# A change to a kernel

A Trainium2 kernel in Tile. Each change is traced through the code before it is run; then its result is given, and at the end why.

## The inputs

From the reference program:

~~~python
D_MODEL = 1024
BATCH = 1
SEQ = 512
DEPTH = 1
CHUNK = 64
Q_BLOCK = 128
N_HEADS_A = 4
HEAD_DIM_A = 128
D_QK_A = 2 * N_HEADS_A * HEAD_DIM_A
D_V_A = 2 * N_HEADS_A * HEAD_DIM_A
D_CONV = D_MODEL
CONV_WIDTH = 3
N_BUCKETS = 32
MAX_DISTANCE = 128
N_GROUPS = 4
EXPERTS_PER_GROUP = 8
N_EXPERTS = N_GROUPS * EXPERTS_PER_GROUP
TOP_K = 2
D_EXPERT = 512
MOE_BLOCK = 512
LN_EPS = 1e-5
RMS_EPS = 1e-6
DEEPNORM_ALPHA = (2.0 * DEPTH) ** 0.25
DEEPNORM_BETA = (8.0 * DEPTH) ** -0.25
N_IN = 2 * D_QK_A + D_V_A + 3 * D_CONV + 2 * D_MODEL
SPLITS = (D_QK_A, 2 * D_QK_A, 2 * D_QK_A + D_V_A,
          2 * D_QK_A + D_V_A + D_CONV, 2 * D_QK_A + D_V_A + 2 * D_CONV,
          2 * D_QK_A + D_V_A + 3 * D_CONV, 2 * D_QK_A + D_V_A + 3 * D_CONV + D_MODEL)
kernel_name = 'hybrid_diffattn_shortconv_hiermoe_deepnorm'
~~~

The reference program's inputs, by name, type and shape:

~~~text
x: float32 [1, 512, 1024]
ln_in_g: float32 [1024]
ln_in_b: float32 [1024]
w_in: float32 [1, 1024, 8192]
b_gate: float32 [1, 2, 1024]
lambda_q: float32 [1, 2, 128]
lambda_k: float32 [1, 2, 128]
subln_g: float32 [1, 256]
rel_bias: float32 [32, 4]
conv_w: float32 [1, 3, 1, 1024]
w_a_proj: float32 [1, 1024, 1024]
w_b_proj: float32 [1, 1024, 1024]
w_o: float32 [1, 1024, 1024]
ln1_g: float32 [1, 1024]
ln1_b: float32 [1, 1024]
w_group: float32 [1, 1024, 4]
b_group: float32 [1, 4]
w_sub: float32 [1, 4, 1024, 8]
b_sub: float32 [1, 4, 8]
w_gate_e: float32 [1, 32, 1024, 512]
w_up_e: float32 [1, 32, 1024, 512]
w_down_e: float32 [1, 32, 512, 1024]
ln2_g: float32 [1, 1024]
ln2_b: float32 [1, 1024]
~~~

## The kernel

This version passes the check below. Parts that the changes do not touch are left out, as marked.

~~~python
from contextlib import ExitStack
import numpy as np
import concourse.bass as bass
import concourse.tile as tile
from concourse import mybir
from concourse._compat import with_exitstack
from concourse.masks import make_identity
F32 = mybir.dt.float32
F32R = mybir.dt.float32r
BF = mybir.dt.bfloat16
I32 = mybir.dt.int32
AF = mybir.ActivationFunctionType
OP = mybir.AluOpType
AX = mybir.AxisListType
PE, ACT, DVE = mybir.EngineType.PE, mybir.EngineType.Activation, mybir.EngineType.DVE
PSUM = bass.MemoryType.PSUM
DRAM = bass.MemoryType.DRAM
S, D = 512, 1024
NT = S // 128
KC = D // 128
H = 4
NE, DE = 32, 512
ALPHA = 2.0 ** 0.25
LAM_INIT = 0.8 - 0.6
SCALE = 128.0 ** -0.5
NEG = -1e30
# ... lines 27 to 32 stand in the diff
    ctx.enter_context(tc.manual_schedule())
    pages = ctx.enter_context(tc.tile_pool(name="pages", bufs=NPAGE))
    small = ctx.enter_context(tc.tile_pool(name="small", bufs=1))
    dram = ctx.enter_context(tc.tile_pool(name="dram", bufs=1, space=DRAM))
    mix = ExitStack()
    work = mix.enter_context(tc.tile_pool(name="work", bufs=2))
    def page(name, shape=(128, 2048), dt=F32):
        return pages.tile(list(shape), dt, name=name, tag="pg")
    class Late:
        def __init__(self, name, dt):
            self.name, self.dt, self.pages = name, dt, {}
        def at(self, k):
# ... lines 45 to 48 left out
    def rows_of(w):
        return w.rearrange("(k p) c -> p k c", p=128)
# ... lines 51 to 55 left out
        nc.vector.tensor_scalar(v, src, scale, eps, op0=OP.mult, op1=OP.add)
# ... lines 57 to 72 left out
        while gens and (until is None or until in gens):
            gens = [g for g in gens if next(g, "end") != "end"]
        return gens
    HALF = (slice(0, 512), slice(512, 1024))
    def norm_stats(t):
        st = work.tile([128, 4, 6], F32, name="ln_st")
# ... lines 79 to 92 left out
        steps = norm_steps(st)
        mv, rs = next(steps)
        for _ in range(lead):
# ... lines 96 to 103 left out
    early = mix.enter_context(tc.tile_pool(name="early", bufs=1))
    relb = early.tile([32, H], F32, name="relb")
    setup = page("setup")
    onehot = setup[0:32, 0:640]
# ... lines 108 to 116 left out
    ident = small.tile([128, 128], F32, name="ident")
    make_identity(nc, ident)
    ones = small.tile([128, 128], F32, name="ones")
    nc.gpsimd.memset(ones, 1.0)
    class Unit:
        def __init__(self, src, name):
            self.src, self.name = src, name
        def load(self):
            self.raw = page("raw_" + self.name, (128, KC, 256))
            nc.sync.dma_start(self.raw, self.src)
# ... lines 127 to 139 left out
    wa, wb, wo = rows_of(a["w_a_proj"][0]), rows_of(a["w_b_proj"][0]), rows_of(a["w_o"][0])
# ... lines 141 to 148 left out
    for j in range(4):
        units.append(Unit(wo[:, :, 256 * j:256 * j + 256], f"wo{j}"))
    NU = len(units)
    state = {"load": 0, "split": 0}
    def prep(load_to, split_to, *engs):
        while state["load"] < min(load_to, NU):
            units[state["load"]].load()
            state["load"] += 1
        while state["split"] < min(split_to, NU):
            units[state["split"]].split(*engs)
# ... lines 159 to 185 stand in the diff
    ps_mm = mix.enter_context(tc.tile_pool(name="ps_mm", bufs=3, space=PSUM))
    ps_lg = mix.enter_context(tc.tile_pool(name="ps_lg", bufs=2, space=PSUM))
    ps_tp = mix.enter_context(tc.tile_pool(name="ps_tp", bufs=2, space=PSUM))
    ps_pv = mix.enter_context(tc.tile_pool(name="ps_pv", bufs=1, space=PSUM))
    for j in range(3):
        units[j].load()
        nc.sync.dma_start(u(j + 1), x_rows[j + 1])
    state["load"] = 3
    UTH = [page(f"uth{i}", (128, 4, S), F32R) for i in range(2)]
# ... lines 195 to 199 left out
            ps = ps_tp.tile([128, 512], F32, name="tp")
# ... lines 201 to 208 left out
    def tok_group(unit, lh, ll, tt, dst):
        ps = ps_mm.tile([128, 512], F32, name="mm")
        o = ps[:, 0:256]
        sl = slice(tt * 128, (tt + 1) * 128)
# ... lines 213 to 231 left out
        steps = norm_steps(norm_stats(u(tt)))
# ... lines 233 to 240 left out
            ps = ps_lg.tile([128, 512], F32, name="lg")
# ... lines 242 to 309 left out
    ps = ps_tp.tile([128, 512], F32, name="tp")
# ... lines 311 to 314 left out
    ps = ps_tp.tile([128, 512], F32, name="tp")
    nc.tensor.matmul(ps[:, 0:1], ones[0:1, :], lam2[:, 3:4])
    nc.vector.tensor_copy(nlam, ps[:, 0:1])
    ps = ps_tp.tile([128, 512], F32, name="tp")
# ... lines 319 to 329 left out
        lg = [ps_lg.tile([128, 512], F32, name="lg") for _ in range(2)]
        sm = work.tile([128, 8], F32, name="sm", bufs=6)
# ... lines 332 to 349 left out
        ps = ps_tp.tile([128, 512], F32, name="tp")
        for kt in range(qb + 1):
            nc.tensor.transpose(ps[:, kt * 128:(kt + 1) * 128], P[:, 0, kt * 128:(kt + 1) * 128], ident)
        pt = att.tile([128, 512], F32, name="pt")
# ... lines 354 to 366 left out
        ps = ps_tp.tile([128, 512], F32, name="tp")
        sl = slice(qb * 128, (qb + 1) * 128)
# ... lines 369 to 396 left out
        ps = ps_mm.tile([128, 512], F32, name="mm")
        sl = slice(c * 128, (c + 1) * 128)
# ... lines 399 to 405 left out
    for tt in range(NT):
# ... lines 407 to 411 left out
    for tt in range(NT):
# ... lines 413 to 418 left out
        for kind in range(2):
# ... lines 420 to 443 left out
    while behind.run or behind.todo:
        behind.step()
    if dump:
        for i in range(2):
            dump("oth", OTH.pages[i].rearrange("p t c -> p (t c)").bitcast(F32), i)
    for j in range(4):
        for c in range(2):
            k = 2 * j + c
            col_group(units[ui], c, oth, otl, lambda o: nc.vector.tensor_mul(m(k), o, m(k)))
# ... lines 453 to 460 stand in the diff
                   allow_small_or_imprecise_dtypes=True)
    tri = early.tile([128, 128], BF, name="tri")
    onesb = early.tile([128, 128], BF, name="onesb")
# ... lines 464 to 492 stand in the diff
        def after_cc(c, o):
            nc.scalar.copy(T[:, c], o)
        def after_ch(c, o):
            k = 2 * j + c
            z, y = T[:, c], T[:, 2 + c]
            tap = lambda i: pcol[:, 16 + 8 * i + k:17 + 8 * i + k]
            nc.vector.tensor_mul(z, o, z)
            nc.scalar.activation(y, z, AF.Identity, scale=tap(2))
            nc.vector.scalar_tensor_tensor(y[:, 1:], z[:, :S - 1], tap(1), y[:, 1:],
# ... lines 502 to 547 left out
    def o_group(j, tt):
        dst = u(tt)[:, j * 256:(j + 1) * 256]
# ... lines 550 to 555 left out
    rows, gates = {}, {}
    def turn_x(tt):
        if tt % 2 == 0:
            XH.append(page(f"xh{tt}", (128, 2, D), F32R))
            XL.append(page(f"xl{tt}", (128, 2, D), F32R))
        x2 = u(tt)
        xt = att.tile([128, KC, 128], F32, name="xt", tag="p", bufs=3)
        for i in range(2):
            ps = ps_tp.tile([128, 512], F32, name="tp")
            for k in range(4):
                nc.tensor.transpose(ps[:, k * 128:(k + 1) * 128],
                                    x2[:, (i * 4 + k) * 128:(i * 4 + k + 1) * 128], ident)
            nc.scalar.copy(xt[:, 4 * i:4 * i + 4], ps.rearrange("p (k t) -> p k t", k=4))
# ... lines 569 to 576 stand in the diff
        ps = ps_pv.tile([128, 256], F32, name="pv")
        for k in range(KC):
            nc.tensor.matmul(ps[:, 0:36], xt[:, k, :], wr[:, k, :], start=(k == 0), stop=(k == KC - 1))
        rows[tt] = ps[:, 0:36]
    grouped = lambda ap: ap.rearrange("p (g s) -> p g s", g=4)
    def gate_steps(tt):
        L = work.tile([128, 36], F32, name="L", bufs=1)
        nc.vector.tensor_add(L, rows.pop(tt), rbias)
        yield
        w = work.tile([128, 16], F32, name="rw")
        col = lambda i: w[:, i:i + 1]
        t4 = work.tile([128, 4], F32, name="t4", bufs=1)
        no = work.tile([128, 4], F32, name="no", bufs=1)
        ms = work.tile([128, NE], F32, name="ms", bufs=1)
        ky = work.tile([128, NE], F32, name="ky", bufs=1)
        oh = [work.tile([128, NE], F32, name=f"oh{i}") for i in range(2)]
# ... lines 593 to 599 left out
        nc.vector.reduce_max(col(3), no, axis=AX.X)
# ... lines 601 to 605 left out
        for i in range(2):
# ... lines 607 to 614 left out
            if i == 0:
                nc.vector.scalar_tensor_tensor(ms, oh[0], 3 * NEG, ms, op0=OP.mult, op1=OP.add)
                yield
        nc.vector.tensor_add(MEM[:, tt, :], oh[0], oh[1])
        nc.vector.tensor_sub(col(8), col(5), col(4))
    def rank(tt):
        mem = MEM[:, tt, :]
        rk = ps_tp.tile([128, 512], F32, name="tp")
        for i in range(tt):
            nc.tensor.matmul(rk[:, 0:NE], onesb, MEM[:, i, :], start=(i == 0), stop=False)
# ... lines 625 to 634 stand in the diff
    def weight_steps(tt):
        w, oh = gates.pop(tt)
        col = lambda i: w[:, i:i + 1]
        g = experts.view(G[:, tt, :])
        nc.vector.scalar_tensor_tensor(col(10), col(9), 1.0, col(2), op0=OP.add, op1=OP.mult)
        yield
        nc.vector.reciprocal(col(11), col(10))
        yield
        nc.vector.tensor_mul(col(12), col(11), col(9))
        nc.vector.tensor_scalar(g, grouped(oh[0]), col(11), None, op0=OP.mult)
# ... lines 645 to 685 stand in the diff
        for j in range(4):
            if tt == 0 and j < 2:
                prep(NU, NU - 1 + j, nc.gpsimd)
# ... lines 689 to 780 stand in the diff
                nc.tensor.matmul(o, part(XH, tt)[:, sl], S_[:, tt], start=(tt == 0), stop=False)
# ... lines 782 to 1090 stand in the diff
    nb = work.tile([128, NT], F32, name="nb2", bufs=1)
    def sums(tt):
        banks[tt] = last_banks[2 * tt:2 * tt + 2]
        for h, ps in zip(HALF, banks[tt]):
            nc.tensor.matmul(ps, ident, u(tt)[:, h], start=True, stop=False)
# ... lines 1096 to 1105 stand in the diff
        yield
    def halves_on_vector(tt):
        return HALF if tt == NT - 1 else HALF[1:]
    def centre(tt):
        for h in halves_on_vector(tt):
            nc.vector.scalar_tensor_tensor(u(tt)[:, h], banks[tt][h.start // 512], mv[:, tt, 0:1], gb_2[:, 0, h],
                                           op0=OP.subtract, op1=OP.mult)
            yield
    def send(tt, h, eng=nc.sync):
# ... lines 1115 to 1140 left out
        for _ in range(4):
# ... lines 1142 to 1174 left out
~~~

## The check

Each version is built for the chip and then run in the instruction-level simulator with its race detector on. The run must end, and the outputs must be finite and agree with the reference within bounds. A version can fail by a data race, a semaphore race, a deadlock, NaN or inf, wrong values, a read of memory that it has not written, or a refusal by the build. The simulator fills memory that was never written with NaN and refuses most reads of bytes that still belong to an earlier tile. Tile gives a tile its slot at its first write; tiles of one tag take their slots in the order in which the code first writes them, while other ready work may be reordered; a deadlock over slots is found when the kernel is built. The race detector takes semaphore waits and drains, with what follows from them, as order. Queue order serves between TensorE's matmuls and transposes, except in the row-tile case below; on another engine it does not order a compute instruction's write after an earlier compute instruction's read, whatever the distance. It also counts as data races, when nothing orders them, two engines on one PSUM bank and 32-partition quadrant, reads included; two matmuls from different row tiles of one tiling mode into one bank and quadrant; and two Pool instructions in which different Q7 cores both read or both write the same 16 partitions, the cores being counted from each operand's start partition. A wait on an engine's compute instruction covers its earlier compute instructions. Most reads of SBUF or PSUM bytes last written under another tensor's name are refused, padding included.

## Change 1, to the kernel above

~~~diff
--- before.py
+++ after.py
@@ -27,6 +27,8 @@
 NPAGE = 22
 NDIFF = 640
 EARLY = 2
+NP = NE // 2
+AHEAD = 14
 @with_exitstack
 def block(ctx: ExitStack, tc, a, out, dump=None, stop=None):
     nc = tc.nc
@@ -159,27 +161,26 @@
             state["split"] += 1
     class Experts:
         def __init__(self):
-            self.free, self.next, self.tiles = 0, 0, {e: [] for e in range(NE)}
-            up = lambda n: a[n][0].rearrange("e (k p) f -> e p k f", p=128)
-            self.g, self.u, self.d = up("w_gate_e"), up("w_up_e"), up("w_down_e")
-            self.order = [(0, i) for i in range(4)]
-            for e in range(NE):
-                self.order += [(e + 1, i) for i in range(4) if e + 1 < NE] + [(e, 4), (e, 5)]
+            self.free, self.next, self.tiles = 0, 0, {}
+            two = "(h g s) (p k) f -> s h p g k f"
+            self.g, self.u = (a[n][0].rearrange(two, h=2, g=2, k=KC) for n in ("w_gate_e", "w_up_e"))
+            self.d = a["w_down_e"][0].rearrange("(h g s) (j p) c -> s h p j g c", h=2, g=2, p=128)
+            self.order = [(i, kind, n) for i in range(NP)
+                          for kind, n in [(c, n) for n in range(4) for c in "gu"] + [("d", n) for n in range(4)]]
         def load(self, more=0):
             self.free += more
-            while self.free and self.next < 6 * NE:
-                e, i = self.order[self.next]
-                if i < 4:
-                    t = page(f"we{e}_{i}", (128, 2, 2, DE))
-                    nc.sync.dma_start(t[:, :, 0], self.g[self.id(e), :, 2 * i:2 * i + 2])
-                    nc.sync.dma_start(t[:, :, 1], self.u[self.id(e), :, 2 * i:2 * i + 2])
+            while self.free and self.next < len(self.order):
+                i, kind, n = self.order[self.next]
+                src = getattr(self, kind)[i // 2, i % 2]
+                if kind == "d":
+                    t = page(f"w{kind}{i}_{n}", (128, 2, D))
+                    nc.sync.dma_start(t, src[:, n])
                 else:
-                    t = page(f"we{e}_{i}", (128, 2, D))
-                    nc.sync.dma_start(t, self.d[self.id(e), :, 2 * i - 8:2 * i - 6])
-                self.tiles[e].append(t)
+                    t = page(f"w{kind}{i}_{n}", (128, 2, 2, DE))
+                    nc.sync.dma_start(t, src[:, :, 2 * n:2 * n + 2])
+                self.tiles[i, kind, n] = t
                 self.next += 1
                 self.free -= 1
-        id = staticmethod(lambda e: e % 4 * 8 + e // 4)
         view = staticmethod(lambda ap: ap.rearrange("p (s g) -> p g s", g=4))
     experts = Experts()
     att = mix.enter_context(tc.tile_pool(name="att", bufs=2))
@@ -453,8 +454,8 @@
             if c == 0:
                 prep(ui + 3, ui + 2)
         ui += 1
-    iota1 = small.tile([128, 64], F32, name="iota1")
-    nc.gpsimd.iota(iota1, pattern=[[1, 64]], base=1, channel_multiplier=0,
+    iota1 = small.tile([128, 128], F32, name="iota1")
+    nc.gpsimd.iota(iota1, pattern=[[1, 128]], base=1, channel_multiplier=0,
                    allow_small_or_imprecise_dtypes=True)
     desc = small.tile([128, NE], F32, name="desc")
     nc.gpsimd.iota(desc, pattern=[[-1, NE]], base=NE, channel_multiplier=0,
@@ -464,29 +465,25 @@
     nc.gpsimd.memset(onesb, 1.0)
     nc.gpsimd.affine_select(out=tri, in_=onesb, pattern=[[1, 128]], compare_op=OP.is_gt, fill=0.0,
                             base=0, channel_multiplier=-1)
-    row = small.tile([128, 4], F32, name="row")
-    nc.gpsimd.iota(row[:, 0:1], pattern=[[0, 1]], base=0, channel_multiplier=1,
+    row1 = small.tile([128, 1], F32, name="row1")
+    nc.gpsimd.iota(row1, pattern=[[0, 1]], base=1, channel_multiplier=1,
                    allow_small_or_imprecise_dtypes=True)
-    slotc = small.tile([128, 4], F32, name="slotc")
-    slotd = small.tile([128, 4], F32, name="slotd")
-    for t, n in ((slotc, 4), (slotd, 2)):
-        for c in range(n):
-            r = t[:, c:c + 1]
-            nc.gpsimd.tensor_scalar(r, row[:, 0:1], 1.0 - 32 * c, None, op0=OP.add)
-            nc.gpsimd.tensor_scalar(row[:, 1:2], r, 1.0, 128.0, op0=OP.is_lt, op1=OP.mult)
-            nc.gpsimd.tensor_add(r, r, row[:, 1:2])
-            if n == 2:
-                nc.gpsimd.tensor_scalar(row[:, 1:2], r, 65.0, -64.0, op0=OP.is_ge, op1=OP.mult)
-                nc.gpsimd.tensor_add(r, r, row[:, 1:2])
-    nc.gpsimd.tensor_scalar(slotc, slotc, 64.0, None, op0=OP.add)
-    nc.gpsimd.tensor_copy(slotd[:, 2:4], slotd[:, 0:2])
+    pairs = small.tile([NP, NP], BF, name="pairs")
+    nc.gpsimd.tensor_copy(pairs, ident[0:NP, 0:NP])
+    expert_no = small.tile([128, NE], F32, name="expert_no")
+    nc.gpsimd.iota(expert_no, pattern=[[1, 8], [8, 4]], base=0, channel_multiplier=0,
+                   allow_small_or_imprecise_dtypes=True)
     XH, XL = [], []
     part = lambda t, tt: t[tt // 2][:, tt % 2, :]
     RK = small.tile([128, NT, NE], F32, name="rk")
     G = small.tile([128, NT, NE], F32, name="g")
+    GP = small.tile([128, NT, NP], F32, name="gp")
+    POS = small.tile([128, NT, NP], F32, name="pos")
+    POST = small.tile([NP, S], BF, name="post")
     MEM = early.tile([128, NT, NE], BF, name="mem")
-    RKT = small.tile([NE, S], BF, name="rkt")
-    CNT = small.tile([1, NE + 1], I32, name="cnt")
+    CNT = small.tile([128, NE], F32, name="cnt")
+    CAP = small.tile([128, NE], F32, name="cap")
+    SEL = small.tile([1, NP], I32, name="sel")
     czh, czl = Late("czh", F32R).at, Late("czl", F32R).at
     for j in range(4):
         T = page(f"conv{j}", (128, 4, S))
@@ -569,8 +566,10 @@
         rows[tt] = xt
     def parts_x(tt):
         x2 = u(tt)
-        nc.scalar.copy(part(XH, tt), x2)
-        nc.gpsimd.tensor_sub(part(XL, tt), x2, part(XH, tt).bitcast(F32))
+        xk = x2.rearrange("t (p k) -> t k p", k=KC)
+        h, l = (part(t, tt).rearrange("t (k p) -> t k p", k=KC) for t in (XH, XL))
+        nc.scalar.copy(h, xk)
+        nc.gpsimd.tensor_sub(l, xk, h.bitcast(F32))
         nc.gpsimd.tensor_scalar(x2, x2, ALPHA, None, op0=OP.mult)
     def logits(tt):
         xt = rows[tt]
@@ -625,10 +624,31 @@
         nc.tensor.matmul(rk[:, 0:NE], tri, mem, start=(tt == 0), stop=True)
         nc.vector.scalar_tensor_tensor(experts.view(RK[:, tt, :]), grouped(rk[:, 0:NE]), 1.0, grouped(mem),
                                        op0=OP.add, op1=OP.mult)
-    def rank_rows(tt):
-        ps = ps_tp.tile([128, 512], F32, name="tp")
-        nc.tensor.transpose(ps[0:NE, 0:128], RK[:, tt, :], ident)
-        nc.scalar.copy(RKT[:, tt * 128:(tt + 1) * 128], ps[0:NE, 0:128])
+    of_pair = lambda ap: ap.rearrange("p t (i j) -> p t i j", j=2)
+    def positions():
+        A, B = of_pair(RK)[:, :, :, 0], of_pair(RK)[:, :, :, 1]
+        ta, tb, tc_, td = (work.tile([128, NT, NP], F32, name=f"pos{i}", bufs=1) for i in range(4))
+        nc.gpsimd.tensor_scalar(ta, A, 32.5, -64.0, op0=OP.is_gt, op1=OP.mult)
+        nc.gpsimd.tensor_scalar(ta, ta, 32.0, None, op0=OP.add)
+        nc.gpsimd.tensor_add(ta, ta, A)
+        nc.vector.tensor_scalar(tb, A, 64.5, None, op0=OP.is_lt)
+        nc.vector.scalar_tensor_tensor(tb, A, 0.5, tb, op0=OP.is_gt, op1=OP.mult)
+        nc.vector.tensor_scalar(tc_, B, 64.5, -128.0, op0=OP.is_gt, op1=OP.mult)
+        nc.vector.scalar_tensor_tensor(tc_, tc_, 64.0, B, op0=OP.add, op1=OP.add)
+        nc.vector.scalar_tensor_tensor(tc_, B, 0.5, tc_, op0=OP.is_gt, op1=OP.mult)
+        nc.vector.tensor_tensor(td, B, CAP[:, 1::2].unsqueeze(1).to_broadcast([128, NT, NP]), op=OP.is_le)
+        nc.vector.tensor_mul(ta, ta, tb)
+        nc.vector.tensor_mul(tc_, tc_, td)
+        nc.vector.tensor_add(POS, ta, tc_)
+    def counts():
+        ct = ps_tp.tile([128, 512], F32, name="tp")
+        for i in range(NT):
+            nc.tensor.matmul(ct[:, 0:NE], onesb, MEM[:, i, :], start=(i == 0), stop=(i == NT - 1))
+        nc.vector.tensor_copy(experts.view(CNT), grouped(ct[:, 0:NE]))
+        nc.gpsimd.memset(CAP[:, 0::2], 64.0)
+        nc.vector.tensor_scalar(CAP[:, 1::2], CNT[:, 0::2], 32.5, 32.0, op0=OP.is_lt, op1=OP.mult)
+        nc.vector.tensor_scalar(CAP[:, 1::2], CAP[:, 1::2], 64.0, None, op0=OP.add)
+        nc.vector.tensor_scalar(SEL, CNT[0:1, 0::2], 32.5, None, op0=OP.is_lt)
     def ratio(tt):
         w, _ = gates[tt]
         nc.scalar.activation(w[:, 9:10], w[:, 8:9], AF.Exp)
@@ -645,41 +665,11 @@
         yield
         nc.vector.scalar_tensor_tensor(g, grouped(oh[1]), col(12), g, op0=OP.mult, op1=OP.add)
         yield
-    def slots(dst, g, tt):
-        nc.vector.tensor_tensor(dst, iota1.unsqueeze(1).to_broadcast([128, 4, 64]),
-                                RK[:, tt, 4 * g:4 * g + 4].unsqueeze(2).to_broadcast([128, 4, 64]),
+    def slots(dst, j, tt):
+        nc.vector.tensor_tensor(dst, iota1.unsqueeze(1).to_broadcast([128, 2, 128]),
+                                POS[:, tt, 2 * j:2 * j + 2].unsqueeze(2).to_broadcast([128, 2, 128]),
                                 op=OP.is_equal)
-    def weigh(sums, part, onehot, g, tt):
-        for e in range(0, 4, 2):
-            o = sums[:, e:e + 2]
-            nc.gpsimd.tensor_tensor(part if tt else o, onehot[:, e:e + 2].bitcast(F32),
-                                    G[:, tt, 4 * g + e:4 * g + e + 2].unsqueeze(2).to_broadcast([128, 2, 64]),
-                                    op=OP.mult)
-            if tt:
-                nc.gpsimd.tensor_add(o, o, part)
-    def slot_weights(dst, ps, sums):
-        nc.tensor.matmul(ps[:, 0:256], ones, sums)
-        nc.scalar.copy(dst, ps[:, 0:256].rearrange("p (e s) -> p e s", e=4))
     last = NT - 1
-    S0 = page("s0", (128, NT, 4, 64), F32R)
-    XG = page("xg0", (128, KC, 256))
-    SG = small.tile([128, 4, 64], F32, name="sg0")
-    sg_part = att.tile([128, 2, 64], F32, name="sg_part", tag="pt")
-    def dispatch_first():
-        banks = [(ps_lg if i < 2 else ps_mm).tile([128, 512], F32, name="lg" if i < 2 else "mm")
-                 for i in range(4)]
-        for t in banks:
-            nc.tensor.matmul(t, onesb, tri[:, 0:1].to_broadcast([128, 512]), start=True, stop=False)
-        return banks
-    def add_tile(banks, tt):
-        for k in range(KC):
-            o = banks[k // 2][:, (k % 2) * 256:(k % 2) * 256 + 256]
-            sl = slice(k * 128, (k + 1) * 128)
-            nc.tensor.matmul(o, part(XH, tt)[:, sl], S0[:, tt], start=False, stop=False)
-            nc.tensor.matmul(o, part(XL, tt)[:, sl], S0[:, tt], start=False, stop=(tt == last and k % 2 == 1))
-            if tt == last and k % 2:
-                i = k // 2
-                nc.scalar.copy(XG[:, 2 * i:2 * i + 2], banks[i].rearrange("p (k s) -> p k s", k=2))
     prep(NU, NU - 2, nc.gpsimd)
     experts.load(EARLY)
     for tt in range(NT):
@@ -689,92 +679,61 @@
             o_group(j, tt)
             if j == 0 and tt > 1:
                 ratio(tt - 2)
-                if tt > 2:
-                    rank_rows(tt - 3)
             if j == 2 and 0 < tt < last:
                 turn_x(tt - 1)
                 parts_x(tt - 1)
             if j == 2 and tt == last or j == 3 and tt == last - 1:
                 rank(tt - 2)
-                if tt == last:
-                    for i in range(2):
-                        slots(S0[:, i], 0, i)
             if j == 3 and 0 < tt < last:
                 logits(tt - 1)
         if tt == last:
             turn_x(last - 1)
             parts_x(last - 1)
-            banks = dispatch_first()
-            add_tile(banks, 0)
             logits(last - 1)
-            add_tile(banks, 1)
-            rank_rows(last - 2)
         layer_norm(u(tt), g1, b1, stats[tt], 4, *([gate_steps(tt - 1)] if 0 < tt < last else []),
                    *([weight_steps(tt - 2)] if tt > 1 else []))
         if dump:
             dump("x2", u(tt), tt)
     ui += 4
-    experts.load(11 - EARLY)
-    for i in range(2):
-        weigh(SG, sg_part, S0[:, i], 0, i)
+    experts.load(AHEAD - EARLY)
     turn_x(last)
     together(gate_steps(last - 1))
     logits(last)
     parts_x(last)
     ratio(last - 1)
     rank(last - 1)
-    slots(S0[:, last - 1], 0, last - 1)
-    rank_rows(last - 1)
-    add_tile(banks, last - 1)
     together(gate_steps(last), weight_steps(last - 1))
-    weigh(SG, sg_part, S0[:, last - 1], 0, last - 1)
     ratio(last)
+    counts()
     rank(last)
-    slots(S0[:, last], 0, last)
-    ct = ps_tp.tile([128, 512], F32, name="tp")
-    for i in range(NT):
-        nc.tensor.matmul(ct[0:1, 0:NE], onesb[:, 0:1], MEM[:, i, :], start=(i == 0), stop=(i == last))
-    nc.vector.tensor_copy(experts.view(CNT[:, 0:NE]), grouped(ct[0:1, 0:NE]))
-    nc.vector.reduce_max(CNT[:, NE:NE + 1], CNT[:, 0:NE], axis=AX.X)
-    rank_rows(last)
-    add_tile(banks, last)
+    positions()
     together(weight_steps(last))
-    weigh(SG, sg_part, S0[:, last], 0, last)
+    nc.gpsimd.tensor_add(GP, of_pair(G)[:, :, :, 0], of_pair(G)[:, :, :, 1])
     if dump:
         dump("rk", RK.rearrange("p t e -> p (t e)"), 0)
         dump("g", G.rearrange("p t e -> p (t e)"), 0)
+        dump("pos", POS.rearrange("p t e -> p (t e)"), 0)
         dump("cnt", CNT, 0)
     mix.close()
     work = ctx.enter_context(tc.tile_pool(name="late", bufs=2))
     mw = ctx.enter_context(tc.tile_pool(name="mw", bufs=2))
-    selb = mw.tile([NE, 16], F32, name="selb", bufs=1)
-    nc.gpsimd.iota(selb, pattern=[[0, 16]], base=0, channel_multiplier=1,
-                   allow_small_or_imprecise_dtypes=True)
-    for c in range(4):
-        for p in range(4):
-            if (p - c) % 4 >= 2:
-                o = selb[:, 4 * c + p:4 * c + p + 1]
-                nc.gpsimd.tensor_scalar(o, o, -1.0, None, op0=OP.add)
     ps_y = ctx.enter_context(tc.tile_pool(name="ps_y", bufs=1, space=PSUM))
     ps_x = ctx.enter_context(tc.tile_pool(name="ps_x", bufs=4, space=PSUM))
     ps_gu = ctx.enter_context(tc.tile_pool(name="ps_gu", bufs=1, space=PSUM))
-    GU = [ps_gu.tile([128, 2, 2, 128], F32, name=f"gu{i}") for i in range(2)]
-    Y = [ps_y.tile([128, 2, 256], F32, name=f"y{i}") for i in range(2)]
-    for t in (*(t[:, 1] for t in GU), *Y):
-        nc.vector.memset(t, 0.0)
-    def dispatch(g):
-        S_ = mw.tile([128, NT, 4, 64], F32R, name="S", bufs=1)
+    GU = [ps_gu.tile([128, DE], F32, name=f"gu{i}") for i in range(2)]
+    Y = [ps_y.tile([128, 512], F32, name=f"y{i}") for i in range(2)]
+    bank = lambda: ps_x.tile([128, 512], F32, name="x")
+    disp, weight = {}, {}
+    def dispatch(j):
+        S_ = mw.tile([128, NT, 2, 128], F32R, name="S", bufs=1)
         for tt in range(NT):
-            slots(S_[:, tt], g, tt)
-        yield
-        XG = page(f"xg{g}", (128, KC, 256))
-        WR = mw.tile([128, 4, 64], F32, name="WR")
-        disp[g] = XG, WR
-        for tt in range(NT):
-            weigh(WR, sg_part, S_[:, tt], g, tt)
+            slots(S_[:, tt], j, tt)
+        XG = page(f"xg{j}", (128, KC, 256))
+        disp[j] = XG
+        yield
         for k in range(KC):
             if k % 2 == 0:
-                ps = ps_x.tile([128, 512], F32, name="x")
+                ps = bank()
             o = ps[:, (k % 2) * 256:(k % 2) * 256 + 256]
             sl = slice(k * 128, (k + 1) * 128)
             for tt in range(NT):
@@ -782,309 +741,217 @@
                 nc.tensor.matmul(o, part(XL, tt)[:, sl], S_[:, tt], start=False, stop=(tt == NT - 1))
             if k % 2:
                 nc.scalar.copy(XG[:, k - 1:k + 1], ps.rearrange("p (k s) -> p k s", k=2))
-            yield
-        slot_weights(WR, ps_x.tile([128, 512], F32, name="x"), WR)
-    def up_round(gu, x, pg):
+                yield
+        ps = bank()
+        for i in range(2):
+            for tt in range(NT):
+                nc.tensor.matmul(ps[:, 2 * i:2 * i + 2], S_[:, tt, i].bitcast(F32), GP[:, tt, 2 * j:2 * j + 2],
+                                 start=(tt == 0), stop=(tt == NT - 1))
+        w = mw.tile([128, 4], F32, name="w")
+        nc.scalar.copy(w, ps[:, 0:4])
+        for i in range(2):
+            weight[2 * j + i] = w[:, 3 * i:3 * i + 1]
+        yield
+    def select(i):
+        return nc.values_load(SEL[0:1, i:i + 1], engines=(PE,), min_val=0, max_val=1,
+                              skip_runtime_bounds_check_because="a comparison's result")
+    def of_rows(t, sel, p):
+        t = t[:, bass.ds(sel, 1)] if p == 0 else t[:, p // 2:p // 2 + 1]
+        return t.rearrange("p o c -> p (o c)")
+    def up(i, sel):
+        base = i % 2 * 128
         for k in range(KC):
-            for j in range(4):
-                nc.tensor.matmul(gu[32 * j:32 * j + 32], x(k),
-                                 pg[k // 2][:, k % 2, :, j * 128:(j + 1) * 128],
-                                 start=(k == 0), stop=(k == KC - 1))
-    def down_round(y, r, ht, pg):
+            for t, kind in zip(GU, "gu"):
+                w = experts.tiles[i, kind, k // 2][:, :, k % 2]
+                for p in range(4):
+                    nc.tensor.matmul(t[32 * p:32 * p + 32], disp[i // 2][:, k, base + 32 * p:base + 32 * p + 32],
+                                     of_rows(w, sel, p), start=(k == 0), stop=(k == KC - 1))
+            if k % 2:
+                experts.load(2)
+            yield
+    def act(gate, up_, w):
+        h = mw.tile([128, DE], F32, name="h", bufs=1)
+        nc.scalar.activation(h, gate, AF.Silu)
+        nc.vector.scalar_tensor_tensor(h, h, w, up_, op0=OP.mult, op1=OP.mult)
+        return h
+    def turn(h):
+        ps = bank()
         for f in range(4):
-            for p in range(4):
-                c = (p - r) % 4
-                nc.tensor.matmul(y(c)[32 * p:32 * p + 32], ht[:, f],
-                                 pg[4 + f // 2][:, f % 2, c * 256:(c + 1) * 256],
-                                 start=(f == 0), stop=(f == 3))
-    def count(e, engines=(PE, ACT, DVE)):
-        return nc.values_load(CNT[0:1, e:e + 1], engines=engines, min_val=0, max_val=S,
-                              skip_runtime_bounds_check_because="a count of at most S tokens")
-    def act(dst, gu):
-        sil = mw.tile([128, 2, 128], F32, name="sil", bufs=1)
-        nc.scalar.activation(sil, gu[:, :, 0, :], AF.Silu)
-        nc.vector.tensor_mul(dst, sil, gu[:, :, 1, :])
-    def gate_up(e, n):
-        XG, _ = disp[e // 4]
-        gu = GU[e % 2]
-        pg = experts.tiles[e]
-        x = lambda q: lambda k: XG[:, k, (e % 4) * 64 + q * 32:(e % 4) * 64 + q * 32 + 32]
-        up_round(gu[:, 0], x(0), pg)
-        with tc.If(n > 32):
-            with tc.If(n > 64) as many:
-                so, rows = more_rows(e)
-                up_round(gu[:, 1], x(1), pg)
-                gate_up_more(e, n, so, rows)
-            with many.Else():
-                up_round(gu[:, 1], x(1), pg)
-        h = mw.tile([128, 2, 128], F32, name="h")
-        act(h, gu)
-        return h
-    def weighted(ht, ps, w, q):
-        nc.vector.tensor_mul(ht, ps.rearrange("p q (j s) -> p q j s", j=4),
-                             w.rearrange("p (q s) -> p q s", q=q).unsqueeze(2)
-                             .to_broadcast([128, q, 4, 32]))
-    def turn(e, h):
-        _, WR = disp[e // 4]
-        ps = ps_x.tile([128, 4, 128], F32, name="x")
-        for q in range(2):
-            nc.tensor.transpose(ps[:, q], h[:, q], ident)
-        ht = mw.tile([128, 2, 4, 32], F32, name="ht", bufs=1)
-        weighted(ht, ps[:, 0:2], WR[:, e % 4], 2)
+            nc.tensor.transpose(ps[:, f * 128:(f + 1) * 128], h[:, f * 128:(f + 1) * 128], ident)
+        ht = mw.tile([128, 4, 128], F32, name="ht", bufs=1)
+        nc.scalar.copy(ht, ps.rearrange("p (f s) -> p f s", f=4))
         return ht
-    def halves(YS, *ys):
-        for i, y in enumerate(ys):
-            nc.scalar.copy(YS[:, 0, 2 * i:2 * i + 2], y)
-        for i, y in enumerate(ys):
-            c = slice(2 * i, 2 * i + 2)
+    def down(i, sel, ht):
+        for f in range(4):
+            for hf in range(2):
+                w = experts.tiles[i, "d", f][:, :, HALF[hf]]
+                for p in range(4):
+                    nc.tensor.matmul(Y[hf][32 * p:32 * p + 32], ht[:, f, 32 * p:32 * p + 32],
+                                     of_rows(w, sel, p), start=(f == 0), stop=(f == 3))
+        experts.load(4)
+    def parts_y(ys):
+        YS = mw.tile([128, 2, D], F32R, name="ys", bufs=1)
+        for c, y in zip(HALF, ys):
+            nc.scalar.copy(YS[:, 0, c], y)
+        for c, y in zip(HALF, ys):
             nc.vector.tensor_sub(YS[:, 1, c], y, YS[:, 0, c].bitcast(F32))
-    def rows_of_tile(sel, slots, tt, st=None, **kw):
-        ps = ps_x.tile([128, 512], F32, name="x")
-        for c in range(4):
-            nc.tensor.matmul(ps[:, c * 128:(c + 1) * 128], sel[:, c],
-                             RKT[:, tt * 128:(tt + 1) * 128])
-        if st is None:
-            st = mw.tile([128, 4, 128], F32R, name="st", **kw)
-        nc.vector.tensor_tensor(st, ps.rearrange("p (c t) -> p c t", c=4),
-                                slots.unsqueeze(2).to_broadcast([128, 4, 128]), op=OP.is_equal)
+        return YS
+    def rows_of(i):
+        ps = bank()
+        nc.tensor.matmul(ps, pairs[:, i:i + 1].to_broadcast([NP, 128]), POST)
+        st = mw.tile([128, S], F32R, name="st", bufs=1)
+        nc.vector.tensor_scalar(st, ps, row1, None, op0=OP.is_equal)
         return st
-    def add_rows(tt, hf, *parts):
-        ps = ps_x.tile([128, 512], F32, name="x")
-        for c in range(2):
-            o = ps[:, c * 256:(c + 1) * 256]
-            for j, (st, YS) in enumerate(parts):
-                for i in range(2):
-                    nc.tensor.matmul(o, st[:, 2 * hf + c], YS[:, i, 2 * hf + c],
-                                     start=(i + j == 0), stop=(i == 1 and j == len(parts) - 1))
-        o = u(tt)[:, HALF[hf]]
-        nc.vector.tensor_add(o, o, ps)
-    def combine(YS, row_tiles, st=None):
-        if st is None:
-            st = row_tiles(0)
-            yield
+    def combine(st, YS):
         for tt in range(NT):
-            now = st
-            if tt + 1 < NT:
-                st = row_tiles(tt + 1)
-            for hf in range(2):
-                add_rows(tt, hf, (now, YS))
+            for c in HALF:
+                ps = bank()
+                for n in range(2):
+                    nc.tensor.matmul(ps, st[:, tt * 128:(tt + 1) * 128], YS[:, n, c], start=(n == 0), stop=(n == 1))
+                o = u(tt)[:, c]
+                nc.vector.tensor_add(o, o, ps)
                 yield
-    def select(experts_of_row, e, **kw):
-        sel = mw.tile([NE, 4, 128], BF, name="sel", bufs=1, **kw)
-        nc.vector.tensor_scalar(sel.rearrange("p c (q s) -> p (c q) s", s=32), experts_of_row,
-                                float(e), None, op0=OP.is_equal)
-        return sel
-    def select_pair(e, **kw):
-        return select(selb.unsqueeze(2).to_broadcast([NE, 16, 32]), e, **kw)
     def advance(gen, n=99):
         for _ in range(n):
             if gen is None or next(gen, "end") == "end":
                 return
-    more = {}
-    def more_rows(e):
-        so = mw.tile([128, NT, 128], F32R, name="so", bufs=1)
-        for i in range(2):
-            nc.vector.scalar_tensor_tensor(so[:, :, 64 * i:64 * i + 64],
-                                           iota1.unsqueeze(1).to_broadcast([128, NT, 64]), 64.0 * (i + 1),
-                                           RK[:, :, e:e + 1].to_broadcast([128, NT, 64]),
-                                           op0=OP.add, op1=OP.is_equal)
-        rows = page("more")
-        for hf in range(2):
-            ps = ps_x.tile([128, 512], F32, name="x")
-            for tt in range(NT):
-                nc.tensor.matmul(ps, so[:, tt], part(XH, tt)[:, HALF[hf]], start=(tt == 0), stop=False)
-                nc.tensor.matmul(ps, so[:, tt], part(XL, tt)[:, HALF[hf]], start=False, stop=(tt == NT - 1))
-            nc.scalar.copy(rows[:, HALF[hf]], ps)
-        return so, rows
-    def gate_up_more(e, n, so, rows):
-        pg = experts.tiles[e]
-        xt = rows[:, 1024:2048].rearrange("p (k s) -> p k s", k=KC)
-        for i in range(2):
-            ps = ps_x.tile([128, 512], F32, name="x")
+    NCH = small.tile([128, NE], F32, name="nch")
+    START = small.tile([128, NE], F32, name="start")
+    NPASS = small.tile([1, 1], I32, name="npass")
+    OVER = small.tile([128, NT, NE], F32, name="over")
+    PASS = small.tile([128, 1], F32, name="pass")
+    def count_over():
+        t, o = (mw.tile([128, NE], F32, name=f"over{i}", bufs=1) for i in range(2))
+        nc.gpsimd.tensor_sub(o, CNT, CAP)
+        nc.gpsimd.tensor_scalar(NCH, o, 0.5, None, op0=OP.is_gt)
+        for n in (128.5, 256.5, 384.5):
+            nc.gpsimd.tensor_scalar(t, o, n, None, op0=OP.is_gt)
+            nc.gpsimd.tensor_add(NCH, NCH, t)
+        nc.gpsimd.tensor_copy(o, NCH)
+        for n in (1, 2, 4, 8, 16):
+            nc.gpsimd.tensor_copy(t, o)
+            nc.gpsimd.tensor_add(o[:, n:], t[:, n:], t[:, :NE - n])
+        nc.gpsimd.tensor_sub(START, o, NCH)
+        nc.gpsimd.tensor_copy(NPASS, o[0:1, NE - 1:NE])
+        nc.gpsimd.tensor_sub(OVER, RK, CAP.unsqueeze(1).to_broadcast([128, NT, NE]))
+        nc.gpsimd.memset(PASS, 0.0)
+    def one_pass():
+        sm = mw.tile([128, 6, NE], F32, name="sm", bufs=1)
+        t4 = mw.tile([128, 3, NT], F32, name="t4", bufs=1)
+        no = mw.tile([1, 1], I32, name="no", bufs=1)
+        big = mw.tile([128, NT, NE], F32, name="big", bufs=1)
+        chunk, ind, tmp = sm[:, 0], sm[:, 1], sm[:, 2]
+        col = lambda i: sm[:, 3, i:i + 1]
+        nc.vector.tensor_scalar(chunk, START, PASS, -1.0, op0=OP.subtract, op1=OP.mult)
+        nc.vector.tensor_tensor(tmp, chunk, NCH, op=OP.is_lt)
+        nc.vector.scalar_tensor_tensor(ind, chunk, -0.5, tmp, op0=OP.is_gt, op1=OP.mult)
+        nc.vector.tensor_scalar(PASS, PASS, 1.0, None, op0=OP.add)
+        nc.vector.tensor_mul(tmp, ind, expert_no)
+        nc.vector.reduce_sum(col(0), tmp, axis=AX.X)
+        nc.vector.tensor_copy(no, col(0)[0:1])
+        ev = nc.values_load(no[0:1, 0:1], min_val=0, max_val=NE - 1)
+        pages_ = {}
+        for n in range(2):
+            for c, w in (("g", "w_gate_e"), ("u", "w_up_e")):
+                t = page(f"over{c}{n}", (128, 4, DE))
+                nc.sync.dma_start(t, a[w][0].rearrange("e (p k) f -> e p k f", k=KC)[bass.ds(ev, 1), :, 4 * n:4 * n + 4])
+                pages_[c, n] = t
+        for n in range(2):
+            t = page(f"overd{n}", (128, 2, D))
+            nc.sync.dma_start(t, a["w_down_e"][0].rearrange("e (j p) c -> e p j c", p=128)[bass.ds(ev, 1), :, 2 * n:2 * n + 2])
+            pages_["d", n] = t
+        nc.vector.tensor_mul(tmp, ind, chunk)
+        nc.vector.reduce_sum(col(1), tmp, axis=AX.X)
+        nc.vector.tensor_scalar(col(1), col(1), 128.0, None, op0=OP.mult)
+        each = ind.unsqueeze(1).to_broadcast([128, NT, NE])
+        nc.vector.tensor_tensor(big, OVER, each, op=OP.mult)
+        nc.vector.reduce_sum(t4[:, 0], big, axis=AX.X)
+        nc.vector.tensor_scalar(t4[:, 0], t4[:, 0], col(1), None, op0=OP.subtract)
+        nc.vector.tensor_tensor(big, experts_g, each, op=OP.mult)
+        nc.vector.reduce_sum(t4[:, 1], big, axis=AX.X)
+        so = mw.tile([128, NT, 128], F32R, name="so", tag="S", bufs=1)
+        for tt in range(NT):
+            nc.vector.tensor_scalar(so[:, tt], iota1, t4[:, 0, tt:tt + 1], None, op0=OP.is_equal)
+        xt = page("over_x", (128, KC, 128))
+        for n in range(2):
+            ps = bank()
             for k in range(4):
-                nc.tensor.transpose(ps[:, k * 128:(k + 1) * 128],
-                                    rows[:, (4 * i + k) * 128:(4 * i + k + 1) * 128], ident)
-            nc.scalar.copy(xt[:, 4 * i:4 * i + 4], ps.rearrange("p (k s) -> p k s", k=4))
-        gu = [ps_x.tile([128, 2, 2, 128], F32, name="x") for _ in range(2)]
-        for t in gu:
-            nc.vector.memset(t, 0.0)
-        ps = ps_x.tile([128, 512], F32, name="x")
+                o = ps[:, k * 128:(k + 1) * 128]
+                sl = slice((4 * n + k) * 128, (4 * n + k + 1) * 128)
+                for tt in range(NT):
+                    nc.tensor.matmul(o, part(XH, tt)[:, sl], so[:, tt], start=(tt == 0), stop=False)
+                    nc.tensor.matmul(o, part(XL, tt)[:, sl], so[:, tt], start=False, stop=(tt == NT - 1))
+            nc.scalar.copy(xt[:, 4 * n:4 * n + 4], ps.rearrange("p (k s) -> p k s", k=4))
+        ps = bank()
         for tt in range(NT):
-            nc.tensor.matmul(ps[:, 0:128], G[:, tt, e:e + 1].to_broadcast([128, 128]), so[:, tt].bitcast(F32),
+            nc.tensor.matmul(ps[:, 0:2], so[:, tt].bitcast(F32), t4[:, 1, tt:tt + 1].to_broadcast([128, 2]),
                              start=(tt == 0), stop=(tt == NT - 1))
-        wo_ = mw.tile([128, 128], F32, name="wo")
-        nc.vector.tensor_copy(wo_, ps[:, 0:128])
-        x = lambda r: lambda k: xt[:, k, 32 * r:32 * r + 32]
-        up_round(gu[0][:, 0], x(0), pg)
-        for r in range(1, 4):
-            with tc.If(n > 64 + 32 * r):
-                up_round(gu[r // 2][:, r % 2], x(r), pg)
-        h = mw.tile([128, 4, 128], F32, name="hm")
-        for i in range(2):
-            act(h[:, 2 * i:2 * i + 2], gu[i])
-        more[e] = h, wo_
-    def turn_more(e):
-        h, wo_ = more.pop(e)
-        ps = ps_x.tile([128, 4, 128], F32, name="x")
-        for r in range(4):
-            nc.tensor.transpose(ps[:, r], h[:, r], ident)
-        ht = mw.tile([128, 4, 4, 32], F32, name="htm", bufs=1)
-        weighted(ht, ps, wo_, 4)
-        return ht
-    def down_more(e, n, ht):
-        pg = experts.tiles[e]
-        ys = []
-        for i in range(2):
-            ps = ps_x.tile([128, 512], F32, name="x")
-            nc.vector.memset(ps, 0.0)
-            ys.append(ps.rearrange("p (c d) -> p c d", c=2))
-        sel = select(row[0:NE, 0:1].unsqueeze(2).to_broadcast([NE, 16, 32]), e, tag="sil")
-        row_tiles = lambda tt: rows_of_tile(sel, slotc, tt, tag=("sp", "so")[tt % 2], bufs=1)
-        st = row_tiles(0)
-        y = lambda c: ys[c // 2][:, c % 2]
-        down_round(y, 0, ht[:, 0], pg)
-        for r in range(1, 4):
-            with tc.If(n > 64 + 32 * r):
-                down_round(y, r, ht[:, r], pg)
-        YS = page("ys_more", (128, 2, 4, 256), F32R)
-        halves(YS, *ys)
-        advance(combine(YS, row_tiles, st))
-    def down(e, n, ht):
-        pg = experts.tiles[e]
-        y = lambda c: Y[c // 2][:, c % 2]
-        r = 2 * (e % 2)
-        down_round(y, r, ht[:, 0], pg)
-        with tc.If(n > 32):
-            with tc.If(n > 64) as many:
-                t = turn_more(e)
-                down_round(y, r + 1, ht[:, 1], pg)
-                down_more(e, n, t)
-            with many.Else():
-                down_round(y, r + 1, ht[:, 1], pg)
-    WR = mw.tile([128, 4, 64], F32, name="WR")
-    sg_part = mw.tile([128, 2, 64], F32, name="sg_part", bufs=1)
-    disp = {0: (XG, WR)}
-    def the_rest(n):
-        with tc.If(n > 192):
-            nth = mw.tile([128, 1], F32, name="nth", bufs=1)
-            lrow = page("lrow", (128, 16, 128))
-            late, le = (lrow[:, i].rearrange("p (t e) -> p t e", e=NE) for i in range(2))
-            oh = lrow[:, 2, 0:NE]
-            nc.vector.memset(nth, float(NE + 1))
-            for tt in range(NT):
-                nc.vector.scalar_tensor_tensor(late[:, tt].rearrange("p (g s) -> p g s", g=4),
-                                               experts.view(RK[:, tt, :]), 192.5, experts.view(G[:, tt, :]),
-                                               op0=OP.is_gt, op1=OP.mult)
-            identr = mw.tile([128, 128], F32R, name="identr", tag="sil", bufs=1)
-            F = page("more")
-            nc.vector.tensor_copy(identr, ident)
-            with tc.For_i(0, NE, 1) as ev:
-                pg = []
-                for i in range(4):
-                    t = page(f"lw{i}", (128, 2, 2, DE))
-                    nc.sync.dma_start(t[:, :, 0], experts.g[bass.ds(ev, 1), :, 2 * i:2 * i + 2])
-                    nc.sync.dma_start(t[:, :, 1], experts.u[bass.ds(ev, 1), :, 2 * i:2 * i + 2])
-                    pg.append(t)
-                for i in range(2):
-                    t = page(f"lw{4 + i}", (128, 2, D))
-                    nc.sync.dma_start(t, experts.d[bass.ds(ev, 1), :, 2 * i:2 * i + 2])
-                    pg.append(t)
-                gs = mw.tile([128, NT], F32, name="gs", bufs=1)
-                nc.vector.tensor_scalar(nth, nth, -1.0, None, op0=OP.add)
-                nc.vector.tensor_scalar(oh, desc, nth, None, op0=OP.is_equal)
-                nc.vector.tensor_tensor(le, late, oh.unsqueeze(1).to_broadcast([128, NT, NE]), op=OP.mult)
-                nc.vector.reduce_sum(gs, le, axis=AX.X)
-                for tt in range(NT):
-                    xt = F[:, 0:1024].rearrange("p (k s) -> p k s", k=KC)
-                    h = F[:, 1024:1536]
-                    ht = F[:, 1536:2048].rearrange("p (f s) -> p f s", f=4)
-                    for i in range(2):
-                        ps = ps_x.tile([128, 512], F32, name="x")
-                        for k in range(4):
-                            sl = slice((4 * i + k) * 128, (4 * i + k + 1) * 128)
-                            o = ps[:, k * 128:(k + 1) * 128]
-                            nc.tensor.matmul(o, part(XH, tt)[:, sl], identr, start=True, stop=False)
-                            nc.tensor.matmul(o, part(XL, tt)[:, sl], identr, start=False, stop=True)
-                        nc.scalar.copy(xt[:, 4 * i:4 * i + 4], ps.rearrange("p (k s) -> p k s", k=4))
-                    for j in range(2):
-                        ps = ps_x.tile([128, 512], F32, name="x")
-                        for k in range(KC):
-                            nc.tensor.matmul(ps, xt[:, k], pg[k // 2][:, k % 2, :, j * 256:(j + 1) * 256],
-                                             start=(k == 0), stop=(k == KC - 1))
-                        o = h[:, j * 256:(j + 1) * 256]
-                        nc.scalar.activation(o, ps[:, 0:256], AF.Silu)
-                        nc.vector.scalar_tensor_tensor(o, o, gs[:, tt:tt + 1], ps[:, 256:512],
-                                                       op0=OP.mult, op1=OP.mult)
-                    ps = ps_x.tile([128, 512], F32, name="x")
-                    for f in range(4):
-                        nc.tensor.transpose(ps[:, f * 128:(f + 1) * 128], h[:, f * 128:(f + 1) * 128], ident)
-                    nc.scalar.copy(ht, ps.rearrange("p (f s) -> p f s", f=4))
-                    for hf in range(2):
-                        ps = ps_x.tile([128, 512], F32, name="x")
-                        for f in range(4):
-                            nc.tensor.matmul(ps, ht[:, f], pg[4 + f // 2][:, f % 2, hf * 512:(hf + 1) * 512],
-                                             start=(f == 0), stop=(f == 3))
-                        o = u(tt)[:, hf * 512:(hf + 1) * 512]
-                        nc.vector.tensor_add(o, o, ps)
-    n, h = {}, {}
-    adding = coming = None
-    def rows_ahead(sel):
-        rows = page("rows", (128, NT, 4, 128), F32R)
+        w = mw.tile([128, 4], F32, name="w")
+        nc.scalar.copy(w[:, 0:2], ps[:, 0:2])
+        ps = bank()
         for tt in range(NT):
-            rows_of_tile(sel, slotd, tt, rows[:, tt])
-        return rows
-    n[0] = count(0)
-    for e in range(NE + 1):
-        if e < NE:
-            if e % 4 == 0 and e + 4 < NE:
-                coming = dispatch(e // 4 + 1)
-                advance(coming, 1)
-            if e + 1 < NE:
-                n[e + 1] = count(e + 1)
-            h[e] = gate_up(e, n[e])
-            experts.load(4)
-            if e == 0:
-                slot_weights(WR, ps_x.tile([128, 512], F32, name="x"), SG)
-                experts.load(1)
-                advance(coming, 2)
-                down(0, n[0], turn(0, h[0]))
-                experts.load(2)
-                continue
-        if e == NE - 1:
+            nc.tensor.transpose(ps[:, tt * 128:(tt + 1) * 128], so[:, tt].bitcast(F32), ident)
+        st = mw.tile([128, S], F32R, name="st2", bufs=1)
+        nc.scalar.copy(st, ps)
+        gu = [bank() for _ in range(2)]
+        for k in range(KC):
+            for t, c in zip(gu, "gu"):
+                nc.tensor.matmul(t, xt[:, k], pages_[c, k // 4][:, k % 4], start=(k == 0), stop=(k == KC - 1))
+        ht = turn(act(*gu, w[:, 0:1]))
+        ys = [bank() for _ in range(2)]
+        for f in range(4):
+            for t, c in zip(ys, HALF):
+                nc.tensor.matmul(t, ht[:, f], pages_["d", f // 2][:, f % 2, c], start=(f == 0), stop=(f == 3))
+        advance(combine(st, parts_y(ys)))
+    experts_g = G
+    POS_T = bank()
+    for tt in range(NT):
+        nc.tensor.transpose(POS_T[0:NP, tt * 128:(tt + 1) * 128], POS[:, tt], ident)
+    nc.scalar.copy(POST, POS_T[0:NP])
+    coming = dispatch(0)
+    advance(coming, 2)
+    sels = {0: select(0)}
+    steps = up(0, sels[0])
+    for _ in range(3):
+        advance(coming, 1)
+        advance(steps, 2)
+    advance(coming)
+    adding = None
+    for i in range(NP):
+        if i % 2 == 0 and i + 2 < NP:
+            coming = dispatch(i // 2 + 1)
+            advance(coming, 1)
+        if i + 1 < NP:
+            sels[i + 1] = select(i + 1)
+        advance(steps)
+        h = act(*GU, weight[i])
+        if i == 0:
+            count_over()
+        else:
+            st = rows_of(i - 1)
+            adding = combine(st, YS)
+        if i == NP - 1:
             gb_2 = page("gb_2", (128, 2, D))
             nc.sync.dma_start(gb_2[:, 0], a["ln2_g"].to_broadcast([128, D]))
             nc.sync.dma_start(gb_2[:, 1], a["ln2_b"].to_broadcast([128, D]))
-        if e > 1:
-            advance(adding, 1)
-            ht = turn(e - 1, h[e - 1])
-            if e < NE:
-                advance(coming, 2)
-            advance(adding, 1)
-        elif e < NE:
-            advance(coming, 2)
-        if e == NE - 2:
-            sel = select_pair(e, tag="S")
-        if e == NE:
-            advance(adding)
-            the_rest(most)
-        if e > 1:
-            advance(adding, 1)
-            down(e - 1, n[e - 1], ht)
-            experts.load(2)
-            advance(adding, 2)
-            if e == NE - 2:
-                last_rows = rows_ahead(sel)
-                most = nc.values_load(CNT[0:1, NE:NE + 1], min_val=0, max_val=S)
-        if e % 4 == 3:
+        for _ in range(2):
+            advance(coming, 1)
+            advance(adding, 3)
+        ht = turn(h)
+        advance(adding, 2)
+        if i % 2:
             advance(coming)
-        if e and e % 2 == 0:
-            YS = page(f"ys{e}", (128, 2, 4, 256), F32R)
-            halves(YS, *Y)
-            if e < NE:
-                adding = combine(YS, lambda tt, sel=select_pair(e - 2): rows_of_tile(sel, slotd, tt))
-    last_banks = [t.rearrange("p a b c -> p (a b c)") for t in GU]
-    last_banks += [ps_x.tile([128, 512], F32, name="x") for _ in range(4)]
-    last_banks += [t.rearrange("p c d -> p (c d)") for t in Y]
+        if i == NP - 1:
+            npass = nc.values_load(NPASS[0:1, 0:1], min_val=0, max_val=16)
+            with tc.If(npass > 0):
+                with tc.For_i(0, npass):
+                    one_pass()
+        down(i, sels[i], ht)
+        YS = parts_y(Y)
+        if i + 1 < NP:
+            steps = up(i + 1, sels[i + 1])
+    last_rows = rows_of(NP - 1)
+    last_banks = [*GU, *(bank() for _ in range(4)), *Y]
     banks = {}
     mv = work.tile([128, NT, 2], F32, name="mv2", bufs=1)
     rs = work.tile([128, NT], F32, name="rs2", bufs=1)
@@ -1096,10 +963,9 @@
         st = work.tile([128, 2, 6], F32, name="st2", bufs=3)
         yield
         for hf, ps in enumerate(banks[tt]):
-            for c in range(2):
-                for i in range(2):
-                    nc.tensor.matmul(ps[:, c * 256:(c + 1) * 256], last_rows[:, tt, 2 * hf + c],
-                                     YS[:, i, 2 * hf + c], start=False, stop=(c + i == 2))
+            for i in range(2):
+                nc.tensor.matmul(ps, last_rows[:, tt * 128:(tt + 1) * 128], YS[:, i, HALF[hf]],
+                                 start=False, stop=(i == 1))
             nc.vector.bn_stats(st[:, hf], ps)
             yield
         nc.vector.bn_aggr(mv[:, tt], st)
~~~

### Trace

1. Hunks in the diff's order.
 - Constants: `NP` = 16 and `AHEAD` = 14 are added.
 - `Experts`: pages are keyed by (pair, kind, n), 12 per pair, all of tag `pg`.
 - Small tiles: `iota1` becomes 128 wide. `row1`, `pairs`, `expert_no`, `GP`, `POS`, `POST`, `CAP` and `SEL` are new; the slot tables and `RKT` go.
 - `parts_x`: the columns of `XH`/`XL` are permuted.
 - `positions`, `counts` and `slots`: ranks become 1..128 positions per pair.
 - Early dispatch (`S0`, `SG`, `banks`) is removed.
 - Late phase: `GU` and `Y` are four PSUM banks and `bank()` rotates four. Tags `S`, `h`, `ht`, `ys`, `st` and `w` are in `mw`.
 - Overflow: `count_over`, and `one_pass` inside `tc.If` and `tc.For_i`.
 - Main loop over 16 pairs, then the final sums.

2. Do weights and ranks agree on the expert? `src = getattr(self, kind)[i // 2, i % 2]` under `(h g s)` gives expert 16·(i%2) + 8·g + i//2. Column 2i+j of `view` (`p (s g)`) is s = i//2, group 2·(i%2)+j, which is the same expert. For i=0: experts 0 and 8; i=5: s=2, h=1, experts 18 and 26; i=15: 23 and 31. `expert_no` holds s + 8g in that order. They agree.

3. Does the feature order agree? Weights use `(p k)`, so row p·8+k sits at partition p, slice k. `parts_x` reads `t (p k) -> t k p` and stores at k·128+p; dispatch takes columns k·128.. as the stationary operand, so partition p of `XG[:, k]` is feature p·8+k. The overflow pages use the same `e (p k) f`. The router reads `xt`, made from `u(tt)`, and is unaffected.

4. Positions by hand.
 - A=1 gives 32+1=33 and A=33 gives 33−32=1; A=65 is zeroed by `tb`.
 - B=1 gives 65. B=65 gives −128+64+65=1, kept only where `CAP` is 96, that is where A's count is at most 32.
 - Block 0 is therefore A's second 32 or B's third 32, and `t[:, bass.ds(sel, 1)]` with `SEL` = (count A < 32.5) selects it. Block 1 uses index 0, blocks 2 and 3 index 1.
 - The mapping is consistent if a token is not in both halves of a pair. The group-choice lines are left out.

5. Are `CAP`, `CNT` and `SEL` written before use? `counts()` precedes `positions()`. `memset(CAP[:, 0::2])` and the VectorE writes of `1::2` cover all 32 columns. `CNT` is written in full from `ct`, whose matmuls over `onesb` fill 128 partitions. This closes.

6. PSUM: do column tiles spoil one another's accumulation? In `up`, four matmuls at partitions 32p write one bank, each with `start=(k == 0)`. The Trainium skill's PSUM page says that a first matmul clears bits over the bank in only the quadrants written, and that different column tiles may access one bank at once. The contraction is a full 128 rows, so no differing row tiles arise. In `dispatch`'s weight product, i=0's group ends before i=1's start clears bits, and data are kept. Banks total 2+2+4=8. This closes.

7. Generator order. `dispatch` yields once after the slots, four times after odd k, and once after the weights. At the start two advances give `XG[:, 0:2]`; three rounds then advance the copies to k=3, 5, 7 while `up(0)` takes k=0-1, 2-3, 4-5; `advance(steps)` takes 6-7. In the middle, dispatch(1) starts at i=0 and is finished by `if i % 2: advance(coming)` at i=1, before `up(2)`. Every slice of `XG` is written before its read.

8. Pages: 14 are loaded ahead. Each pair frees 8 in `up` (four `load(2)`) and 4 in `down` (`load(4)`), 12 against 12 consumed. `XG` takes at most two more: dispatch(2) first writes at i=2, after `up(1)` ended its reads of `XG` 0. The lines that set the base pages of `u` are left out, so the sum of 22 cannot be formed entirely.

9. Single-slot tags of `mw` in the main loop.
 - `ys`: `combine` has 4·2=8 yields and gets 3+3+2=8 advances before the next `parts_y(Y)`.
 - `st`: `rows_of(i - 1)` comes after the earlier `combine` was emitted.
 - `h`: read by `turn(h)` within the same trip.
 - `ht`: written in `turn`, read in `down` of the same trip, then rewritten in the next trip. For i=0..14 all four close.

10. The last trip, i=15, adds `one_pass()`. Which single-slot tags does it take anew?
 - `S` (by `so`): dispatch(7) ended at i=13, closed.
 - `ys`: pair 14's combine is fully emitted, closed.
 - `h`: pair 15's `h` was read by `turn(h)` already, closed.
 - `st2`, `sm`, `t4`, `no` and `big`: used only in the pass.
 - `ht`: the order is `ht = turn(h)`, then the `tc.If(npass > 0)` with `one_pass()`, then `down(i, sels[i], ht)`. Inside the pass stands `ht = turn(act(*gu, w[:, 0:1]))`, and `turn` does `mw.tile([128, 4, 128], F32, name="ht", bufs=1)`.

11. Does something free that slot first? Pair 15's `ht` has as its last readers the `down` matmuls (`ht[:, f, 32 * p:32 * p + 32]`), which follow the If block in the code. The pass's `ht` is first written by `nc.scalar.copy(ht, ...)` and needs the one slot of tag `ht`, so it must wait for those readers. Could `down` be moved ahead? The If is a discrete unit, `tc.manual_schedule()` is on, and the pass's own TensorE matmuls precede `down` on that queue. The write inside the block waits on a release from after the block, while the instructions after the block wait for it to end. Whether `npass` is 0 at run time does not matter: the block is traced and scheduled regardless.

12. Remaining places. `count_over`'s prefix sum uses a copy `t` for each shift and is correct; 1024 assignments with more than 64 each give at most 15 passes, within `max_val=16`. In `one_pass`, `bank()` holds `gu` (2) plus `turn` (1), then `ys` (2), within four. `mw` has about 22 KiB, comparable with the removed tiles.

13. Weighing: the mappings, PSUM use and generator order hold. The `ht` cycle exists on every schedule and is met at the build, before any value is computed. The forecast is a slot deadlock.

Verdict before the run: it deadlocks (chance of passing: 5 in 100).

### Result

The version deadlocked.

~~~text
DeadlockException: Deadlock detected!
Tile ht_8283 (needed by I-8111, BassTileConditionalBlock from kernel.py::946) is waiting for a slot of tag 'ht' (without tag= or offset=, a tile's tag is its name) of pool 'mw' (bufs=1); all of that tag's slots are held by ht_8087.
If the tiles on a line above must be live at the same time, raise bufs= for their tag or give some of them another tag.
  line 1037, in kernel: with tile.TileContext(nc) as tc:
~~~

## Trying a fix

Steps 10 and 11 found it: `ht_8283` is the pass's tile, inside the block I-8111; `ht_8087` is pair 15's, held for `down` after that block. Running `down` first frees the slot without giving up `h` or `ys`, and needs no extra space.

~~~diff
--- before.py
+++ after.py
@@ -942,4 +942,5 @@
         if i % 2:
             advance(coming)
+        down(i, sels[i], ht)
         if i == NP - 1:
             npass = nc.values_load(NPASS[0:1, 0:1], min_val=0, max_val=16)
@@ -947,5 +948,4 @@
                 with tc.For_i(0, npass):
                     one_pass()
-        down(i, sels[i], ht)
         YS = parts_y(Y)
         if i + 1 < NP:
~~~

At the If, pair 15's `h` and `ht` have had their last readers, pair 14's combine is emitted, and `YS = parts_y(Y)` follows, so `h`, `ht` and `ys` are free for the pass. `Y` merely stays in its own two banks, which the pass does not touch. No tile is added, and pair 15's weight pages are released earlier. What remains is a fault that the deadlock hid, in the runtime loop or in values resting on left-out lines. Chance of passing: 70 in 100.

The patched version passed the check.

The run confirms that with `down` ahead of the block the kernel builds and its outputs agree; the patched version was not run on a chip. It does not show whether `npass` exceeded 0, so the values computed in `one_pass` may be untested. The patch cures the fault and gives up no part of the change: only the last pair's `down` and the pass change places, while `parts_y(Y)` stays behind both.

## Why change 1 failed

The rule comes from the message: tiles that must be live together need more slots or different tags; otherwise one must see its last reader before the other is written. Before the change, `turn`'s `ht` also had one slot. The last expert's was held across the block of `the_rest`, whose own `ht` is a view of the page `F`. In `down` it was held into the block and last read there, and `turn_more` named its own tile `htm`. So neither block asked for the slot held outside it.

On a chip. The build stops while the instructions are being ordered, so no program exists and nothing reaches a chip.

The trace in hindsight. Steps 10 and 11 decided it. Steps 4 and 8 rested partly on left-out lines, as they said. That the patched version passed settles the doubts over page supply, space and the other single-slot tags.

To carry over. When a conditional block writes a new tile of a tag that is also used outside it, directly or through a helper, count the tiles of that tag that are written before the block and still have a reader after it. If they hold all of the tag's slots, and that reader cannot be moved ahead of the block, as under `tc.manual_schedule()` here, the block's request can never be met.
